# PSUM bank assignment for the second-half FFN transposes and the FFN product banks

A Trainium2 kernel in Tile, reviewed for correctness before it was run.

## The reference

~~~python
import math
import jax, jax.numpy as jnp
from jax import lax
import numpy as np
D_MODEL = 1024
BATCH = 1
SEQ = 1024
DEPTH = 1
CHUNK = 64
HEAD_DIM = 64
EPS = 1e-6
ROPE_THETA = 10000.0
A_HEADS = 4
A_LEFT_CHUNKS = 8
A_BAND = (A_LEFT_CHUNKS + 1) * CHUNK
REL_CLIP = 128
B_HEADS = 4
IDX_HEADS = 4
IDX_DIM = 64
TOPK_MAX = 256
Q_BLOCK = 128
C_WIDTH = 512
C_BLOCKS = 8
C_BLOCK_DIM = C_WIDTH // C_BLOCKS
C_CONV = 4
LRU_C = 8.0
N_BRANCH = 3
A_WIDTH = A_HEADS * HEAD_DIM
B_WIDTH = B_HEADS * HEAD_DIM
MIX_WIDTH = A_WIDTH + B_WIDTH + C_WIDTH
D_FF = -(-8 * D_MODEL // (3 * 256)) * 256
IN_SPLITS = (A_WIDTH, A_WIDTH, A_WIDTH,
             B_WIDTH, B_WIDTH, B_WIDTH,
             IDX_HEADS * IDX_DIM, IDX_DIM, IDX_HEADS,
             C_WIDTH, C_WIDTH,
             N_BRANCH * D_MODEL)
D_IN = sum(IN_SPLITS)
kernel_name = "hybrid_chunk_attn_dsa_rglru_gated"
def rms_norm(x, g):
    x32 = x.astype(jnp.float32)
    y = x32 * lax.rsqrt(jnp.mean(x32 * x32, axis=-1, keepdims=True) + EPS)
    return (y * g.astype(jnp.float32)).astype(x.dtype)
def rope_tables(seq):
    pos = jnp.arange(seq, dtype=jnp.float32)
    inv = 1.0 / (ROPE_THETA ** (jnp.arange(0, HEAD_DIM, 2, dtype=jnp.float32) / HEAD_DIM))
    ang = pos[:, None] * inv[None, :]
    ang = jnp.concatenate([ang, ang], axis=-1)
    return jnp.cos(ang), jnp.sin(ang)
def apply_rope(x, cos, sin):
    shape = (cos.shape[0],) + (1,) * (x.ndim - 3) + (cos.shape[1],)
    c, s = cos.reshape(shape), sin.reshape(shape)
    x32 = x.astype(jnp.float32)
    x1, x2 = jnp.split(x32, 2, axis=-1)
    rot = jnp.concatenate([-x2, x1], axis=-1)
    return (x32 * c + rot * s).astype(x.dtype)
def split_cols(z):
    offs, acc = [], 0
    for w in IN_SPLITS[:-1]:
        acc += w
        offs.append(acc)
    return jnp.split(z, offs, axis=-1)
def chunk_relpos_attention(q, k, v, rel_bias, rel_idx):
    b, s, h, d = q.shape
    n_c = s // CHUNK
    qc = q.reshape(b, n_c, CHUNK, h, d)
    pad = ((0, 0), (A_LEFT_CHUNKS, 0), (0, 0), (0, 0), (0, 0))
    kp = jnp.pad(k.reshape(b, n_c, CHUNK, h, d), pad)
    vp = jnp.pad(v.reshape(b, n_c, CHUNK, h, d), pad)
    kb = jnp.concatenate([kp[:, j:j + n_c] for j in range(A_LEFT_CHUNKS + 1)], axis=2)
    vb = jnp.concatenate([vp[:, j:j + n_c] for j in range(A_LEFT_CHUNKS + 1)], axis=2)
    sc = jnp.einsum('bcqhd,bckhd->bhcqk', qc, kb).astype(jnp.float32) * (d ** -0.5)
    bias = rel_bias.astype(jnp.float32)[:, rel_idx]
    sc = sc + bias[:, None]
    key_chunk = jnp.arange(n_c)[:, None] - A_LEFT_CHUNKS + jnp.arange(A_BAND)[None, :] // CHUNK
    valid = key_chunk >= 0
    sc = jnp.where(valid[None, None, :, None, :], sc, -jnp.inf)
    p = jax.nn.softmax(sc, axis=-1).astype(v.dtype)
    o = jnp.einsum('bhcqk,bckhd->bcqhd', p, vb)
    return o.reshape(b, s, h * d)
def indexer_sparse_attention(q, k, v, qi, ki, wi):
    b, s, h, d = q.shape
    topk = min(TOPK_MAX, s // 4)
    n_blk = s // Q_BLOCK
    key_chunk = jnp.arange(s) // CHUNK
    bidx = jnp.arange(b)[:, None, None]
    scale = d ** -0.5
    def to_blocks(t):
        return jnp.moveaxis(t.reshape((b, n_blk, Q_BLOCK) + t.shape[2:]), 1, 0)
    def block(args):
        blk, qb, qib, wib = args
        q_chunk = (blk * Q_BLOCK + jnp.arange(Q_BLOCK)) // CHUNK
        admissible = key_chunk[None, :] <= q_chunk[:, None]
        dots = jnp.einsum('bqhe,bse->bqhs', qib, ki).astype(jnp.float32)
        score = jnp.einsum('bqhs,bqh->bqs', jax.nn.relu(dots), wib.astype(jnp.float32))
        score = jnp.where(admissible[None], score, -jnp.inf)
        _, idx = lax.top_k(score, topk)
        sel_valid = (idx // CHUNK) <= q_chunk[None, :, None]
        ks = k[bidx, idx]
        vs = v[bidx, idx]
        att = jnp.einsum('bqhd,bqkhd->bhqk', qb, ks).astype(jnp.float32) * scale
        att = jnp.where(sel_valid[:, None], att, -jnp.inf)
        p = jax.nn.softmax(att, axis=-1).astype(v.dtype)
        return jnp.einsum('bhqk,bqkhd->bqhd', p, vs)
    out = lax.map(block, (jnp.arange(n_blk), to_blocks(q), to_blocks(qi), to_blocks(wi)))
    return jnp.moveaxis(out, 0, 1).reshape(b, s, h * d)
def rglru_branch(xc, yc, conv_w, conv_b, wa, ba, wx, bx, lam):
    b, s, c = xc.shape
    xp = jnp.pad(xc, ((0, 0), (C_CONV - 1, 0), (0, 0)))
    u = conv_b + sum(xp[:, j:j + s] * conv_w[j] for j in range(C_CONV))
    ub = u.reshape(b, s, C_BLOCKS, C_BLOCK_DIM)
    r = jax.nn.sigmoid(jnp.einsum('bsgi,gij->bsgj', ub, wa).reshape(b, s, c) + ba)
    i = jax.nn.sigmoid(jnp.einsum('bsgi,gij->bsgj', ub, wx).reshape(b, s, c) + bx)
    log_a = -LRU_C * r.astype(jnp.float32) * jax.nn.softplus(-lam.astype(jnp.float32))
    a = jnp.exp(log_a)
    gated_in = jnp.sqrt(-jnp.expm1(2.0 * log_a)) * (i * u).astype(jnp.float32)
    def combine(left, right):
        a1, b1 = left
        a2, b2 = right
        return a1 * a2, a2 * b1 + b2
    _, hs = lax.associative_scan(combine, (a, gated_in), axis=1)
    return hs.astype(xc.dtype) * jax.nn.gelu(yc)
def setup_inputs(seed: int = 0) -> dict:
    key = jax.random.key(seed)
    ks = jax.random.split(key, 20)
    f32 = jnp.float32
    nrm = lambda k, shp: jax.random.normal(k, shp, f32)
    x = nrm(ks[0], (BATCH, SEQ, D_MODEL))
    g_mix = 1.0 + 0.02 * nrm(ks[1], (DEPTH, D_MODEL))
    w_in = nrm(ks[2], (DEPTH, D_MODEL, D_IN)) * D_MODEL ** -0.5
    qk_gain_a = 1.0 + 0.02 * nrm(ks[3], (DEPTH, 2, HEAD_DIM))
    rel_bias = 0.1 * nrm(ks[4], (DEPTH, A_HEADS, 2 * REL_CLIP + 1))
    qk_gain_b = 1.0 + 0.02 * nrm(ks[5], (DEPTH, 2, HEAD_DIM))
    g_idx_k = 1.0 + 0.02 * nrm(ks[6], (DEPTH, IDX_DIM))
    conv_w = nrm(ks[7], (DEPTH, C_CONV, C_WIDTH)) * C_CONV ** -0.5
    conv_b = 0.01 * nrm(ks[8], (DEPTH, C_WIDTH))
    lru_wa = nrm(ks[9], (DEPTH, C_BLOCKS, C_BLOCK_DIM, C_BLOCK_DIM)) * C_BLOCK_DIM ** -0.5
    lru_ba = 0.01 * nrm(ks[10], (DEPTH, C_WIDTH))
    lru_wx = nrm(ks[11], (DEPTH, C_BLOCKS, C_BLOCK_DIM, C_BLOCK_DIM)) * C_BLOCK_DIM ** -0.5
    lru_bx = 0.01 * nrm(ks[12], (DEPTH, C_WIDTH))
    a_c = jax.random.uniform(ks[13], (DEPTH, C_WIDTH), f32, 0.9, 0.999)
    a0 = a_c ** (1.0 / LRU_C)
    lru_lambda = jnp.log(a0) - jnp.log1p(-a0)
    b_gate = 0.01 * nrm(ks[14], (DEPTH, N_BRANCH * D_MODEL))
    row_scale = jnp.concatenate([jnp.full((A_WIDTH,), A_WIDTH ** -0.5, f32),
                                 jnp.full((B_WIDTH,), B_WIDTH ** -0.5, f32),
                                 jnp.full((C_WIDTH,), C_WIDTH ** -0.5, f32)])
    w_branch = nrm(ks[15], (DEPTH, MIX_WIDTH, D_MODEL)) * row_scale[None, :, None]
    w_out = nrm(ks[16], (DEPTH, D_MODEL, D_MODEL)) * D_MODEL ** -0.5
    g_ffn = 1.0 + 0.02 * nrm(ks[17], (DEPTH, D_MODEL))
    w_ffn_in = nrm(ks[18], (DEPTH, D_MODEL, 2 * D_FF)) * D_MODEL ** -0.5
    w_ffn_out = nrm(ks[19], (DEPTH, D_FF, D_MODEL)) * D_FF ** -0.5
    return {"x": x, "g_mix": g_mix, "w_in": w_in, "qk_gain_a": qk_gain_a, "rel_bias": rel_bias,
            "qk_gain_b": qk_gain_b, "g_idx_k": g_idx_k, "conv_w": conv_w, "conv_b": conv_b,
            "lru_wa": lru_wa, "lru_ba": lru_ba, "lru_wx": lru_wx, "lru_bx": lru_bx,
            "lru_lambda": lru_lambda, "b_gate": b_gate, "w_branch": w_branch, "w_out": w_out,
            "g_ffn": g_ffn, "w_ffn_in": w_ffn_in, "w_ffn_out": w_ffn_out}
def reference(x, g_mix, w_in, qk_gain_a, rel_bias, qk_gain_b, g_idx_k, conv_w, conv_b,
              lru_wa, lru_ba, lru_wx, lru_bx, lru_lambda, b_gate, w_branch, w_out,
              g_ffn, w_ffn_in, w_ffn_out):
    b, s, _ = x.shape
    cos, sin = rope_tables(s)
    q_in_band = A_LEFT_CHUNKS * CHUNK + jnp.arange(CHUNK)
    rel_idx = jnp.clip(q_in_band[:, None] - jnp.arange(A_BAND)[None, :], -REL_CLIP, REL_CLIP) + REL_CLIP
    for l in range(DEPTH):
        h = rms_norm(x, g_mix[l])
        z = h @ w_in[l]
        aq, ak, av, bq, bk, bv, iq, ik, iw, cx, cy, gt = split_cols(z)
        hd = lambda t, n: t.reshape(b, s, n, HEAD_DIM)
        y_a = chunk_relpos_attention(rms_norm(hd(aq, A_HEADS), qk_gain_a[l, 0]),
                                     rms_norm(hd(ak, A_HEADS), qk_gain_a[l, 1]),
                                     hd(av, A_HEADS), rel_bias[l], rel_idx)
        q_b = apply_rope(rms_norm(hd(bq, B_HEADS), qk_gain_b[l, 0]), cos, sin)
        k_b = apply_rope(rms_norm(hd(bk, B_HEADS), qk_gain_b[l, 1]), cos, sin)
        q_i = apply_rope(iq.reshape(b, s, IDX_HEADS, IDX_DIM), cos, sin)
        k_i = apply_rope(rms_norm(ik, g_idx_k[l]), cos, sin)
        w_i = iw * (IDX_HEADS ** -0.5 * IDX_DIM ** -0.5)
        y_b = indexer_sparse_attention(q_b, k_b, hd(bv, B_HEADS), q_i, k_i, w_i)
        y_c = rglru_branch(cx, cy, conv_w[l], conv_b[l], lru_wa[l], lru_ba[l],
                           lru_wx[l], lru_bx[l], lru_lambda[l])
        gates = jax.nn.sigmoid(gt + b_gate[l]).reshape(b, s, N_BRANCH, D_MODEL)
        wb = w_branch[l]
        merged = (gates[:, :, 0] * (y_a @ wb[:A_WIDTH])
                  + gates[:, :, 1] * (y_b @ wb[A_WIDTH:A_WIDTH + B_WIDTH])
                  + gates[:, :, 2] * (y_c @ wb[A_WIDTH + B_WIDTH:]))
        x = x + merged @ w_out[l]
        gu = rms_norm(x, g_ffn[l]) @ w_ffn_in[l]
        g_, u_ = jnp.split(gu, 2, axis=-1)
        x = x + (jax.nn.silu(g_) * u_) @ w_ffn_out[l]
    return x
_drawn_inputs = setup_inputs
def setup_inputs(seed=0):
    import zlib
    import numpy as np
    out = dict(_drawn_inputs(seed))
    spreads = {}
    factors = {'g_mix': 4.817,
     'qk_gain_a': 8.0,
     'rel_bias': 8.0,
     'qk_gain_b': 8.0,
     'g_idx_k': 8.0,
     'conv_b': 2.882,
     'lru_ba': 40.019,
     'lru_bx': 39.357,
     'b_gate': 26.327,
     'g_ffn': 11.352}
    for name, (base, spread) in spreads.items():
        noise = np.random.default_rng([zlib.crc32(name.encode()), seed]).standard_normal(out[name].shape)
        drawn = base * np.exp(spread * noise) if base else spread * noise
        out[name] = __import__('jax').numpy.asarray(drawn.astype(out[name].dtype))
    for name, factor in factors.items():
        out[name] = (out[name] * factor).astype(out[name].dtype)
    return out
~~~

## The kernel before

This version deadlocked:

~~~text
DeadlockException: Deadlock detected!
Tile fb_15_9154 (needed by I-9155, InstDMACopy from kernel.py::1037) is waiting for a slot of tag 's44' of pool 'arena' (bufs=1); all of that tag's slots are held by fa_6_8862.
Tile fb_19_9286 (needed by I-9287, InstDMACopy from kernel.py::1037) is waiting for a slot of tag 's9' of pool 'arena' (bufs=1); all of that tag's slots are held by fa_10_8994.
Tile fw_16_8913 (needed by I-8914, InstActivation from kernel.py::86) is waiting for a slot of tag 's8' of pool 'arena' (bufs=1); all of that tag's slots are held by fwl_8_8785.
Tile fa_14_9119 (needed by I-9120, InstDMACopy from kernel.py::1011) is waiting for a slot of tag 's15' of pool 'arena' (bufs=1); all of that tag's slots are held by s34_9_8900.
Tile fwh_17_8996 (needed by I-8998, InstActivation from kernel.py::86) is waiting for a slot of tag 's5' of pool 'arena' (bufs=1); all of that tag's slots are held by fw_9_8788.
Tile B_8677 (needed by I-8678, InstMatmult from kernel.py::908) is waiting for a slot of tag 'B1' of pool 'ps2' (bufs=1); all of that tag's slots are held by B_8607.
Tile B_8684 (needed by I-8685, InstMatmult from kernel.py::908) is waiting for a slot of tag 'B2' of pool 'ps2' (bufs=1); all of that tag's slots are held by B_8642.
Tile hh_494_8760 (needed by I-8762, InstActivation from kernel.py::86) is waiting for a slot of tag 's11' of pool 'arena' (bufs=1); all of that tag's slots are held by xn_470_8523.
[cut]
~~~

Parts that the change does not touch are left out, as marked.

~~~python
from contextlib import ExitStack
import numpy as np
import concourse.bass as bass
import concourse.tile as tile
from concourse import mybir
from concourse._compat import with_exitstack
from concourse.masks import make_identity
F32 = mybir.dt.float32
F32R = mybir.dt.float32r
I32 = mybir.dt.int32
BF16 = mybir.dt.bfloat16
AF = mybir.ActivationFunctionType
OP = mybir.AluOpType
AX = mybir.AxisListType
PSUM = bass.MemoryType.PSUM
T = 1024
D = 1024
NT = 8
KD = 8
DFF = 2816
NF = DFF // 128
EPS = 1e-6
BIG = 1.0e30
TOPK = 256
W0AT = 1
BATCH = ((0, 2), (2, 2), (4, 4))
AHEAD = 4
NSLOT = 50
NRING = 7
NPAIR = 6
TILES = ((6, 3, 2, 4), (7, 5, 4))
ON_POOL = ('12', '21')
NPS = 0
YL = 3
ORDER = ("KAAGKKKAKKAKAKKKKKKAGGGAKKKKAYAKGGAGAKKKKKKKAKKKAZ"
         "AAAKKGKGZKKKKBCBGBCBCBCBBBZBBFBFBGGBBBBTTWFFWWFFWWW")
COL_AQ, COL_AK, COL_AV = 0, 256, 512
COL_BQ, COL_BK, COL_BV = 768, 1024, 1280
COL_IDX = 1536
COL_CX, COL_CY, COL_GT = 1860, 2372, 2884
SMALL = [("g_mix", 8), ("g_ffn", 8), ("conv_w", 16), ("conv_b", 4), ("bax", 8), ("lam", 4),
# ... lines 42 to 46 left out
NSMALL = _o
class Slots:
    of = {}
    def __init__(self, pool, slots):
        self.pool = pool
        self.free_list = list(slots)
        n = len(self.free_list)
        self.low = n
        self.n = 0
    def get(self, shape=(128, 1024), dtype=F32, name="w"):
# ... lines 57 to 59 left out
        t = self.pool.tile(list(shape), dtype, name=f"{name}_{self.n}", tag=f"s{i}", padded_shape=None)
# ... lines 61 to 67 left out
def hybrid_kernel(ctx: ExitStack, tc: tile.TileContext, x, small, cs, bias_a, lru_w, w_idx, w_zg, w_c, w_g, w_b,
                  w_o, w_fi, w_fo, out):
    nc = tc.nc
    V, S, G, PE = nc.vector, nc.scalar, nc.gpsimd, nc.tensor
    const = ctx.enter_context(tc.tile_pool(name="const", bufs=1))
    arena = ctx.enter_context(tc.tile_pool(name="arena", bufs=1))
    dram = ctx.enter_context(tc.tile_pool(name="dram", bufs=1, space=bass.MemoryType.DRAM))
    sl = Slots(arena, range(NRING, NSLOT))
    ring = Slots(arena, range(NRING))
    ident = const.tile([128, 128], F32, name="ident")
    make_identity(nc, ident)
    sm = const.tile([128, NSMALL], F32, name="sm")
    nc.sync.dma_start(sm, small)
    y_dram = [dram.tile([128, T], F32, name=f"yd{n}") for n in range(8)]
# ... lines 82 to 84 left out
    def split(raw, hi, lo, eng=None):
        S.activation(hi, raw, AF.Copy)
        (eng or V).tensor_tensor(lo, raw, hi.bitcast(F32), op=OP.subtract)
    def load_split(src, shape, name, sl=None, pin=False):
        sl = ring if sl is None else sl
        raw = sl.get(shape, F32, name + "r")
        ins = nc.sync.dma_start(raw, src)
        if pin:
            tc.keep_in_program_order(ins)
        hi = sl.get(shape, F32R, name + "h")
        lo = sl.get(shape, F32R, name + "l")
        split(raw, hi, lo)
        sl.free(raw)
# ... lines 98 to 102 left out
    def rsqrt(dst, src, n, scale, eng=None):
        E = G if eng is None else eng
        v = const.tile([128, n], F32, name="rs_v", tag=f"rsv{n}", bufs=2)
        y = const.tile([128, n], F32, name="rs_y", tag=f"rsy{n}", bufs=2)
        t = const.tile([128, n], F32, name="rs_t", tag=f"rst{n}", bufs=2)
# ... lines 108 to 110 left out
        for it in range(3):
            E.tensor_tensor(t, y, y, op=OP.mult)
            E.tensor_tensor(t, t, v, op=OP.mult)
            if E is V:
                V.scalar_tensor_tensor(dst if it == 2 else y, t, 1.5, y, op0=OP.add, op1=OP.mult)
            else:
                G.tensor_scalar(t, t, 1.5, None, op0=OP.add)
                G.tensor_tensor(dst if it == 2 else y, t, y, op=OP.mult)
    ps = tc.tile_pool(name="ps", bufs=1, space=PSUM)
    psum = ps.__enter__()
    def gbank(shape=(128, 512)):
        return psum.tile(list(shape), F32, name="G", tag="G", bufs=2)
    def sbank(shape=(128, 1024)):
        return psum.tile(list(shape), F32, name="S", tag="S", bufs=2)
    def tbank(shape=(128, 512)):
        return psum.tile(list(shape), F32, name="T", tag="T", bufs=2)
    ss_x = const.tile([128, NT], F32, name="ss_x")
    rs_x = const.tile([128, NT], F32, name="rs_x")
# ... lines 129 to 173 left out
    def bc(ap, n):
        a = list(ap.ap)
        return bass.AP(tensor=ap.tensor, offset=ap.offset, ap=[a[0], *a[1:-1], [0, n], a[-1]])
    LO, HI = slice(0, 64), slice(64, 128)
    def stack(p, e, o, scale=None):
        for dst, own, other in ((e, LO, HI), (o, HI, LO)):
            if scale is None:
                S.activation(dst[own], p[own], AF.Copy)
                V.tensor_sub(dst[other], p[own], dst[own].bitcast(F32))
# ... lines 183 to 186 left out
    def both(p, kh, kl, scale=None):
        for e, own in enumerate((LO, HI)):
            for half in (LO, HI):
                if scale is None:
                    S.activation(kh[e][half], p[own], AF.Copy)
                else:
                    S.activation(kh[e][half], p[own], AF.Copy, scale=scale[own])
            for half in (LO, HI):
                if scale is None:
                    V.tensor_sub(kl[e][half], p[own], kh[e][own].bitcast(F32))
                else:
# ... lines 198 to 208 left out
    iw = const.tile([128, NT, 4], F32, name="iw")
    qi = [sl.get((128, T), F32R, "qi") for _ in range(4)]
    kih, kil = sl.get((128, T), F32R, "kih"), sl.get((128, T), F32R, "kil")
    for g in range(2):
# ... lines 213 to 230 left out
        ssk = const.tile([128, 4], F32, name="ssk", bufs=2)
        V.tensor_reduce(ssk, sq, axis=AX.X, op=OP.add)
        rsk = const.tile([128, 4], F32, name="rsk", bufs=2)
# ... lines 234 to 297 left out
    def head_rstd(z):
        sq = sl.get((128, 16, 64), F32, "sq")
        S.activation(sq, z.rearrange("p t h d -> p (t h) d"), AF.Square)
        s16 = const.tile([128, 16], F32, name="s16", bufs=2)
        V.tensor_reduce(s16, sq, axis=AX.X, op=OP.add)
        r16 = const.tile([128, 16], F32, name="r16", bufs=2)
# ... lines 304 to 325 left out
    ga8 = const.tile([128, 1], F32, name="ga8")
# ... lines 327 to 346 left out
    def attention(i, b0, pr, qk, v, mask, yT, isB=False):
# ... lines 348 to 350 left out
        PT = []
        for e in range(2):
            h = 2 * pr + e
            sb = dots(sbank(), q[e][:, 128 * i:128 * i + 128], kh[e], kl[e], 128 * b0, w)
            P = sl.get((128, 1024), F32, "P")
            nm = const.tile([128, 1], F32, name="nm", bufs=4)
            V.tensor_tensor_reduce(P[:, 0:w], sb, mask(h), -1.0, 3.0e38, op0=OP.add,
                                   op1=OP.min, accum_out=nm)
            sm_ = const.tile([128, 1], F32, name="sum", bufs=4)
            S.activation(P[:, 0:w], P[:, 0:w], AF.Exp, bias=nm, scale=-1.0, accum_out=sm_)
            rc = const.tile([128, 1], F32, name="rc", bufs=4)
# ... lines 362 to 433 left out
    sp = const.tile([128, 4], F32, name="sp")
    softplus_neg(sp, smc("lam", 0, 4), 4)
    sp2 = const.tile([128, 4], F32, name="sp2")
    V.tensor_scalar(sp2, sp, 2.0, None, op0=OP.mult)
    spm4 = const.tile([128, 4], F32, name="spm4")
    V.tensor_scalar(spm4, sp, -4.0, None, op0=OP.mult)
    hb = const.tile([128, 32], F32, name="hb")
# ... lines 441 to 502 left out
    gq8 = const.tile([128, 64], F32, name="gq8")
    G.tensor_scalar(gq8, smc("gb", 0, 64), 0.125, None, op0=OP.mult)
    gk = smc("gb", 64, 64)
    def bm(ap, n):
        return ap[:, None, :].to_broadcast([128, n, ap.shape[-1]])
    def qk_B(gi, tabs):
        ws = z_group(gi)
# ... lines 510 to 544 left out
    nbig = const.tile([128, 1], F32, name="nbig")
    V.memset(nbig, -BIG)
    junk_v = const.tile([128, T], mybir.dt.uint8, name="junk_v")
    junk_s = const.tile([128, T], mybir.dt.int8, name="junk_s")
    class Chain:
# ... lines 550 to 567 left out
        def col(self, name, dt):
            if name not in self.tiles:
                self.tiles[name] = const.tile([128, len(self.every)], dt, name=name + self.eng)
# ... lines 571 to 629 left out
    def steps_topk():
        cv, cs = Chain("V", TILES[0], len(TILES[0])), Chain("S", TILES[1], 6 - len(TILES[0]))
        slots = [sl.get((128, 2 * T), BF16, "key") for _ in range(2)]
        keys, at = {}, [0, 0]
        for i in cv.tl:
            w = (i + 1) * 128
            n = 0 if at[0] + w <= 2 * T else 1
            keys[i] = slots[n][:, at[n]:at[n] + w]
            at[n] += w
            V.tensor_copy(keys[i], score[i].bitcast(BF16)[:, 1::2])
        junk = slots[1][:, at[1]:2 * T]
        for bit in range(31, -1, -1):
            cs.round(bit)
# ... lines 643 to 661 left out
    m2 = const.tile([128, 384], BF16, name="m2")
    m01 = const.tile([128, 256], BF16, name="m01")
# ... lines 664 to 681 left out
    g_dram = [dram.tile([128, T], F32, name=f"gd{n}") for n in range(24)]
    gates = list(range(24))
    def gate_bias(n):
        return hb[:, 8 + 8 * (n % 3) + n // 3:9 + 8 * (n % 3) + n // 3]
# ... lines 686 to 688 left out
            w = load_split_col(w_g[n], "wg")
            gt = ring.get((128, T), F32, "gate")
            for hf in range(2):
                p = z_col(w, hf)
                S.activation(gt[:, 512 * hf:512 * hf + 512], p, AF.Tanh, scale=0.5, bias=gate_bias(n))
            nc.gpsimd.dma_start(g_dram[n], gt)
            ring.free(gt, *w)
            yield
    tq = {}
    def steps_T():
        tmp = Slots(arena, sl.free_list[:4])
        sl.free_list = sl.free_list[4:]
        for kp in range(2):
            if kp:
                yield
            q = {}
            for nm, k0, half in (("12", 0, 1), ("11", 0, 0), ("22", 4, 1), ("21", 4, 0)):
                q[nm] = tmp.get((128, 2, 512), F32, "tq")
                for i in range(2):
                    hi, lo = (a[:, 512 * half:512 * half + 512].bitcast(F32) for a in hT[k0 + 2 * kp + i])
                    E = (G if nm in ON_POOL else V)
                    E.tensor_tensor(q[nm][:, i], hi, lo, op=OP.add)
            V.tensor_sub(q["11"], q["12"], q["11"])
            (G if "T3" in ON_POOL else V).tensor_tensor(q["12"], q["22"], q["12"], op=OP.subtract)
            V.tensor_sub(q["22"], q["22"], q["11"])
            (G if "T4" in ON_POOL else V).tensor_tensor(q["21"], q["21"], q["22"], op=OP.subtract)
            for name, src in (("T2", "22"), ("T3", "12"), ("T1", "11"), ("T4", "21")):
                tq[name, kp] = (sl.get((128, 2, 512), F32R, "tqh"), sl.get((128, 2, 512), F32R, "tql"))
                split(q[src], *tq[name, kp], G if name == "T1" else V)
                tmp.free(q[src])
        ring.free_list += sl.free_list + tmp.free_list
        sl.free_list = []
        p1_from[0] = ring
        yield
    nb_ = [0]
    def mbank():
        nb_[0] += 1
        return (gbank, tbank, sbank)[nb_[0] // 2 % 3]()[:, 0:512]
    p1, p1_from = {}, [sl]
    def quarter(name, k):
        if name in ("11", "21"):
            return (a[:, 0:512] for a in hT[k + 4 * (name == "21")])
        if name == "22":
            return (a[:, 512:1024] for a in hT[k + 4])
        return (a[:, k % 2] for a in tq[name, k // 2])
    def g_prod(w, i, name, bank_=None):
        p = (bank_ or mbank)()
        for k in range(4):
            mm3(p, w[0][:, i, k], w[1][:, i, k], *quarter(name, k), k == 0, k == 3)
        return p
    def split_g(raw, n, pool, eng=None):
        if n == 1:
            t = pool.get((128, 2, 4, 128), F32R, "gw")
            split(raw, t[:, 0:1], t[:, 1:2], eng)
            return t[:, 0:1], t[:, 1:2], t
        hi, lo = pool.get((128, n, 4, 128), F32R, "gwh"), pool.get((128, n, 4, 128), F32R, "gwl")
        split(raw, hi, lo, eng)
        return hi, lo, hi, lo
    def load_g(n, pool):
        a = pool.get((128, 2, 4, 128), F32, "ga")
        nc.sync.dma_start(a.rearrange("p h k c -> p (h k) c"), w_g[n])
        return a
    def gate_out(n, hf, t):
        S.activation(t, t, AF.Tanh, scale=0.5, bias=gate_bias(n))
        nc.gpsimd.dma_start(g_dram[n][:, 512 * hf:512 * hf + 512], t)
    def steps_F():
        for j in range(NPAIR):
            a = load_g(gf[2 * j], ring)
            w = split_g(a, 2, ring)
            ring.free(a)
            if j % 2 == 0:
                pair = p1_from[0].get((128, 2, 512), F32, "p1")
            x = pair[:, j % 2]
            p1[j] = x, pair
            y = ring.get((128, 512), F32, "gy")
            S.activation(x, g_prod(w, 0, "11", gbank), AF.Copy)
            V.tensor_add(y, x, g_prod(w, 1, "21", gbank))
            gate_out(gf[2 * j], 0, y)
            ring.free(*w[2:], y)
            yield
    def steps_W():
        for j in range(NPAIR):
            a = load_g(gf[2 * j], ring)
            b = load_g(gf[2 * j + 1], ring)
            s12 = ring.get((128, 2, 4, 128), F32, "s12")
            s34 = ring.get((128, 2, 4, 128), F32, "s34")
            G.tensor_tensor(s12[:, 0], b[:, 0], b[:, 1], op=OP.add)
            G.tensor_tensor(s12[:, 1], s12[:, 0], a[:, 0], op=OP.subtract)
            G.tensor_tensor(s34[:, 1], a[:, 1], s12[:, 1], op=OP.subtract)
            G.tensor_tensor(s34[:, 0], a[:, 0], b[:, 0], op=OP.subtract)
            w4 = split_g(s34[:, 1:2], 1, ring)
            w12 = split_g(s12, 2, ring)
            w3 = split_g(s34[:, 0:1], 1, ring)
            w22 = split_g(b[:, 1:2], 1, ring)
            ring.free(a, b, s12, s34)
            x, pair = p1[j]
            xy_ = ring.get((128, 2, 512), F32, "gxy")
            u, y = xy_[:, 0], xy_[:, 1]
            S.activation(y, g_prod(w4, 0, "22"), AF.Copy)
            V.tensor_add(x, x, g_prod(w12, 1, "T2"))
            V.tensor_add(u, x, g_prod(w3, 0, "T3"))
            p5 = g_prod(w12, 0, "T1")
            V.tensor_add(x, x, p5)
            G.tensor_tensor(x, x, y, op=OP.add)
            V.tensor_add(y, u, p5)
            V.tensor_add(u, u, g_prod(w22, 0, "T4"))
            for w in (w4, w12, w3, w22):
                ring.free(*w[2:])
            gate_out(gf[2 * j], 1, x)
            gate_out(gf[2 * j + 1], 0, u)
            gate_out(gf[2 * j + 1], 1, y)
            ring.free(xy_)
            if j % 2 or j == NPAIR - 1:
                ring.free(pair)
            yield
    gf = gates[24 - 2 * NPAIR:]
    st = {"A": steps_A(), "B": steps_B(), "C": steps_C(), "G": steps_G(), "Z": steps_zB(), "K": steps_topk(),
          "Y": steps_zA(), "T": steps_T(), "F": steps_F(), "W": steps_W()}
    for ch in ORDER:
        next(st[ch])
    for q in st.values():
        assert next(q, None) is None
    rl = ring.free_list
    for hi, lo in hT:
        sl.free(hi, lo)
    hl = sl.free_list
    ring.free_list = rl[:4] + hl[:YL] + rl[4:11 - YL]
    sl.free_list = hl[YL:]
    for name in ("T2", "T3", "T1", "T4"):
        if name == "T4":
            sl.free_list += rl[11 - YL:]
        for kp in range(2):
            sl.free(*tq[name, kp])
    wb = load_split(w_b[0], (128, KD, 128), "wb", pin=True)
    yT = {}
    def load_gate(n):
        gt = sl.get((128, T), F32, "gl")
        tc.keep_in_program_order(nc.sync.dma_start(gt, g_dram[n]))
        return gt
    g0 = {}
    for b, ns in ((2, (4, 5, 6, 7)), (0, (0, 1)), (1, (2, 3))):
        for n in ns:
            yT[n] = load_split(y_dram[n], (128, T), "y", sl, True)
        g0[b] = load_gate(b)
    M = [[None, None] for _ in range(4)]
    def load_wo(q):
        w = [sl.get((128, 2, 512), F32, "wo") for _ in range(2)]
        for kp in range(2):
            tc.keep_in_program_order(nc.sync.dma_start(w[kp], w_o[q, :, 2 * kp:2 * kp + 2]))
        return w
    def comb(dst, a, op, b, eng=G):
        for o, x_, y_ in zip(dst, a, b):
            eng.tensor_tensor(o, x_, y_, op=op)
    def o_split(a, w):
        r = []
        for src, pool in ((a, sl), (w, ring)):
            for kp in range(2):
                hi, lo = pool.get((128, 2, 512), F32R, "oh"), pool.get((128, 2, 512), F32R, "ol")
                split(src[kp], hi, lo)
                r.append((hi, lo))
        return r
    for ot in range(8):
        if ot:
            wb = load_split(w_b[ot], (128, KD, 128), "wb", pin=True)
        if ot % 2 == 0:
            for hf in range(2):
                M[ot // 2][hf] = sl.get((128, 2, 512), F32, "m")
        if ot == 4:
            b11, b12 = load_wo(0), load_wo(1)
            A11 = [M[kp][1] for kp in range(2)]
            nxt = [o_split(A11, b11)]
        if ot == 6:
            ts = [sl.get((128, 2, 512), F32, "t") for _ in range(2)]
            comb(ts, b12, OP.subtract, b11)
            sl.free(*b11)
        for q, (b, ks) in enumerate(((2, (4, 5, 6, 7)), (0, (0, 1)), (1, (2, 3)))):
            gt = load_gate(3 * ot + b) if ot else g0[b]
            mt = sl.get((128, T), F32, "mt") if q else None
            for hf in range(2):
                c = slice(512 * hf, 512 * hf + 512)
                m = M[ot // 2][hf][:, ot % 2]
                p = mbank()
                for k in ks:
                    mm3(p, wb[0][:, k], wb[1][:, k], yT[k][0][:, c], yT[k][1][:, c], k == ks[0], k == ks[-1])
                V.scalar_tensor_tensor(mt[:, c] if q else m, gt[:, c], 1.0, p, op0=OP.add, op1=OP.mult)
                if q:
                    V.tensor_add(m, m, mt[:, c])
            if q:
                sl.free(mt)
            sl.free(gt)
        ring.free(*wb)
    for n in range(8):
        sl.free(*yT[n])
    ring.free_list += [sl.free_list.pop(0) for _ in range(1)]
    x2 = []
    for t in range(NT):
        xt = sl.get((128, D), F32, "x2")
        tc.keep_in_program_order(nc.sync.dma_start(xt, x[128 * t:128 * t + 128, :]))
        x2.append(xt)
    x2_dram = [dram.tile([128, D], F32, name=f"x2d{t}") for t in range(NT)]
    hb_ = {}
    ss2 = const.tile([128, NT], F32, name="ss2")
    rs2 = const.tile([128, NT], F32, name="rs2")
    def norm2(g):
        xn = []
        for t in range(4 * g, 4 * g + 4):
            j = sl.get((128, D), F32, "xn")
            S.activation(j, x2[t], AF.Square, accum_out=ss2[:, t:t + 1])
            rsqrt(rs2[:, t:t + 1], ss2[:, t:t + 1], 1, 1.0 / D, V)
            V.tensor_scalar(j, x2[t], rs2[:, t:t + 1], None, op0=OP.mult)
            nc.gpsimd.dma_start(x2_dram[t], x2[t])
            sl.free(x2[t])
            xn.append(j)
        return xn
    def evac2(xn, kp, at=None):
        raw = sl.get((128, 2, 512), F32, "h2r")
        for k in (2 * kp, 2 * kp + 1):
            p = bank((128, 4, 128), None if at is None else (at + k) % 4)
            for j in range(4):
                PE.transpose(p[:, j], xn[j][:, 128 * k:128 * k + 128], ident)
            S.activation(raw[:, k % 2], p.rearrange("p a b -> p (a b)"), AF.Copy, scale=smc("g_ffn", k))
        return raw
    def keep(name, g, raw):
        hb_[name, g] = (sl.get((128, 2, 512), F32R, "hh"), sl.get((128, 2, 512), F32R, "hl"))
        split(raw, *hb_[name, g])
    def trans2_first(xn):
        raws = [evac2(xn, kp, 0) for kp in range(4)]
        sl.free(*xn)
        for g in range(2):
            keep("11", g, raws[g])
            keep("21", g, raws[2 + g])
        return raws
    def trans2_second(xn, raws):
        pairs = [(evac2(xn, g), evac2(xn, 2 + g)) for g in range(2)]
        sl.free(*xn)
        for g in range(2):
            b11, b21 = raws[g], raws[2 + g]
            b12, b22 = pairs[g]
            t2 = sl.get((128, 2, 512), F32, "t2")
            V.tensor_sub(b11, b12, b11)
            G.tensor_tensor(b12, b22, b12, op=OP.subtract)
            V.tensor_sub(t2, b22, b11)
            G.tensor_tensor(b21, b21, t2, op=OP.subtract)
            for name, r in (("T2", t2), ("T3", b12), ("T1", b11), ("22", b22), ("T4", b21)):
                keep(name, g, r)
                sl.free(r)
    b22, b21 = load_wo(3), load_wo(2)
    A12, A21, A22 = ([M[kp + d][h] for kp in range(2)] for h, d in ((1, 2), (0, 0), (0, 2)))
    ss = [sl.get((128, 2, 512), F32, "s") for _ in range(2)]
    def o_prep(n):
        if n == "5":
            comb(ss, A21, OP.add, A22, V)
        elif n == "6":
            comb(ts, b22, OP.subtract, ts)
            comb(ss, ss, OP.subtract, A11, V)
        elif n == "4":
            comb(ts, ts, OP.subtract, b21)
        elif n == "7":
            comb(b12, b22, OP.subtract, b12)
            comb(A21, A11, OP.subtract, A21)
        elif n == "3":
            comb(ss, A12, OP.subtract, ss)
        r = o_split(*{"5": (ss, ts), "6": (ss, ts), "4": (A22, ts), "7": (A21, b12), "2": (A12, b21), "3": (ss, b22)}[n])
        for f in {"4": (A22, ts), "7": (A11, A21, b12), "3": (A12, ss, b21, b22)}.get(n, ()):
            sl.free(*f)
        return r
    adds = {"1": ((1, 0, 1),), "5": ((1, 1, 1), (0, 1, 1)), "6": ((1, 1, 1),), "4": ((0, 0, -1),),
            "7": ((0, 0, 1), (0, 1, 1)), "2": ((1, 0, 1),), "3": ((1, 1, 1),)}
    order = "1564723"
    nxt.append(o_prep("5"))
    ps.__exit__(None, None, None)
    ps = tc.tile_pool(name="ps2", bufs=1, space=PSUM)
    psum = ps.__enter__()
    nb_ = [0]
    def bank(shape=(128, 512), at=None):
        i = nb_[0] % 8 if at is None else at
        nb_[0] += at is None
        return psum.tile(list(shape), F32, name="B", tag=f"B{i}")
    for s_, n in enumerate(order):
        while len(nxt) < min(2 if s_ < 3 else 3, 7 - s_):
            nxt.append(o_prep(order[s_ + len(nxt)]))
        cur = nxt.pop(0)
        if n == "1":
            X = [bank(at=t) for t in range(4)]
        for t in range(4):
            if n in "167":
                p = X[t]
            else:
                p = bank(at=4 + t)
            c = slice(128 * t, 128 * t + 128)
            for k in range(4):
                (ah, al), (wh, wl) = cur[k // 2], cur[2 + k // 2]
                mm3(p, ah[:, k % 2, c], al[:, k % 2, c], wh[:, k % 2], wl[:, k % 2], k == 0 and n not in "67", k == 3,
                    skip_group_check=True)
            for h, ch, sign in adds[n]:
                xs = x2[4 * h + t][:, 512 * ch:512 * ch + 512]
                V.scalar_tensor_tensor(xs, p, 0.5 * sign, xs, op0=OP.mult, op1=OP.add)
        for i, q in enumerate(cur):
            (ring if i > 1 else sl).free(*q)
        if n == "7":
            xn = norm2(0)
            raws2 = trans2_first(xn)
    xn = norm2(1)
    early, late = ring.free_list[:4], ring.free_list[4:]
    more = [sl.free_list.pop(0) for _ in range(14 - len(early) - len(late))]
    rw = Slots(arena, early[:2] + late[:6])
    rr = Slots(arena, early[2:] + more + late[6:])
    NH = NF // 2
    seq = [NH * f + kk for kk in range(NH) for f in range(2)]
    fw, gx, xb = {}, {}, {}
    pair_dram = [[dram.tile([128, 2, 512], F32, name=f"pd{m}_{kk}") for kk in range(NH)] for m in range(3)]
    s4_dram = [dram.tile([128, 2, 512], F32, name=f"s4d{q}") for q in range((NH + 1) // 2)]
    def split_w(raw, n):
        if n == 1:
            t = rw.get((128, 2, 4, 128), F32R, "fw")
            split(raw, t[:, 0:1], t[:, 1:2])
            return t[:, 0:1], t[:, 1:2], t
        hi, lo = rw.get((128, n, 4, 128), F32R, "fwh"), rw.get((128, n, 4, 128), F32R, "fwl")
        split(raw, hi, lo)
        return hi, lo, hi, lo
    def load_a(j):
        a = rr.get((128, 2, 4, 128), F32, "fa")
        nc.sync.dma_start(a.rearrange("p h k c -> p (h k) c"), w_fi[j, 0])
        fw[j] = (a, split_w(a, 2))
    def prod(w, i, name, p, first=True, last=True):
        for k in range(4):
            hi, lo = hb_[name, k // 2]
            mm3(p, w[0][:, i, k], w[1][:, i, k], hi[:, k % 2], lo[:, k % 2], k == 0 and first, k == 3,
                skip_group_check=True)
        return p
    nx_, ny_ = [0], [0]
    def xbank():
        nx_[0] += 1
        return bank(at=nx_[0] % 3)
    def ybank():
        ny_[0] += 1
        return bank(at=3 + ny_[0] % 5)
    def ffn_first(j):
        load_a(j)
        g = gx[j] = sl.get((128, 2, 512), F32, "gx")
        w = fw[j][1]
        xb[j] = prod(w, 0, "11", xbank())
        S.activation(g[:, 0], xb[j], AF.Copy)
        V.tensor_add(g[:, 0], g[:, 0], prod(w, 1, "21", ybank()))
        rw.free(*w[2:])
    def ffn_rest(j):
        a = fw[j][0]
        b = rr.get((128, 2, 4, 128), F32, "fb")
        nc.sync.dma_start(b.rearrange("p h k c -> p (h k) c"), w_fi[j, 1])
        s12 = rr.get((128, 2, 4, 128), F32, "s12")
        s34 = rr.get((128, 2, 4, 128), F32, "s34")
        G.tensor_tensor(s12[:, 0], b[:, 0], b[:, 1], op=OP.add)
        G.tensor_tensor(s12[:, 1], s12[:, 0], a[:, 0], op=OP.subtract)
        G.tensor_tensor(s34[:, 0], a[:, 0], b[:, 0], op=OP.subtract)
        G.tensor_tensor(s34[:, 1], a[:, 1], s12[:, 1], op=OP.subtract)
        w12 = split_w(s12, 2)
        w34 = split_w(s34, 2)
        w22 = split_w(b[:, 1:2], 1)
        rr.free(a, b, s12, s34)
        f, kk = j // NH, j % NH
        if f == 0:
            act[0], act[1] = (sl.get((128, 2, 512), F32, "act") for _ in range(2))
        g, x = gx[j], xb[j]
        a0, a1 = act[0][:, f], act[1][:, f]
        prod(w12, 1, "T2", x, False)
        S.activation(g[:, 1], x, AF.Copy)
        p5 = prod(w12, 0, "T1", ybank())
        S.activation(a1, p5, AF.Copy)
        gate(g[:, 0])
        prod(w34, 0, "T3", x, False)
        V.tensor_add(a1, a1, x)
        prod(w34, 1, "22", p5, False)
        V.tensor_add(g[:, 1], g[:, 1], p5)
        gate(g[:, 1])
        prod(w22, 0, "T4", x, False)
        V.tensor_mul(a0, g[:, 0], x)
        V.tensor_mul(a1, a1, g[:, 1])
        for w in (w12, w34, w22):
            rw.free(*w[2:])
        sl.free(g)
        if f == 0:
            return
        (a11, a12), (a21, a22) = ((act[h][:, 0], act[h][:, 1]) for h in range(2))
        s = sl.get((128, 2, 512), F32, "ss")
        if kk % 2 == 0:
            act["s4"] = sl.get((128, 2, 512), F32, "s4")
        s4 = act["s4"]
        nc.gpsimd.dma_start(pair_dram[0][kk], act[0])
        V.tensor_add(s[:, 0], a21, a22)
        V.tensor_sub(s[:, 1], s[:, 0], a11)
        V.tensor_sub(a21, a11, a21)
        V.tensor_sub(s4[:, kk % 2], a12, s[:, 1])
        nc.gpsimd.dma_start(pair_dram[1][kk], s)
        nc.gpsimd.dma_start(pair_dram[2][kk], act[1])
        sl.free(act[0], act[1], s)
        if kk % 2 or kk == NH - 1:
            n = kk % 2 + 1
            nc.gpsimd.dma_start(s4_dram[kk // 2][:, 0:n], s4[:, 0:n])
            sl.free(s4)
    act = {}
    def gate(t):
        S.activation(t, t, AF.Silu)
    for n in range(2):
        ffn_first(seq[n])
    trans2_second(xn, raws2)
    for n in range(NF):
        ffn_rest(seq[n])
        if n + 2 < NF:
            ffn_first(seq[n + 2])
        if n + 3 == NF:
            fore, sl.free_list = sl.free_list, []
            for nm in ("11", "21"):
                for g in range(2):
                    sl.free(*hb_.pop((nm, g)))
            sl.free_list, fore = fore, sl.free_list
    for pair in hb_.values():
        sl.free(*pair)
    ring = Slots(arena, fore + rw.free_list + rr.free_list + sl.free_list[:9])
    sl.free_list = sl.free_list[9:]
    def load(t, src):
        tc.keep_in_program_order(nc.sync.dma_start(t, src))
        return t
    def split_pair(raw, n=2):
        if n == 1:
            t = ring.get((128, 2, 512), F32R, "fo")
            split(raw, t[:, 0:1], t[:, 1:2])
            return t[:, 0:1], t[:, 1:2], t
        hi, lo = ring.get((128, 2, 512), F32R, "foh"), ring.get((128, 2, 512), F32R, "fol")
        split(raw, hi, lo)
        return hi, lo, hi, lo
    xr, b34 = [], {}
    def load_x(t):
        xr.append(load(sl.get((128, D), F32, "xr"), x2_dram[t]))
    def split_act(m, kk):
        raw = load(ring.get((128, 2, 512), F32, "fa"), pair_dram[m][kk])
        a = split_pair(raw)
        ring.free(raw)
        return a
    def weights(kk, q):
        return load(ring.get((128, 2, 512), F32, "fw"), w_fo[kk, :, q:q + 2])
    def prep1(kk):
        B = weights(kk, 0)
        a = split_act(0, kk)
        if kk > 2:
            load_x(kk - 3)
        w = split_pair(B)
        ring.free(B)
        return a, w
    def prep2(kk):
        B = ring.get((128, 512), F32, "fw")
        load(B, w_fo[kk, :, 1])
        b34[kk] = load(sl.get((128, 2, 512), F32, "fw2"), w_fo[kk, :, 2:4])
        a = split_act(1, kk)
        ts = ring.get((128, 2, 512), F32, "T12")
        V.tensor_sub(ts[:, 0], b34[kk][:, 0], B)
        V.tensor_sub(ts[:, 1], b34[kk][:, 1], ts[:, 0])
        w = split_pair(ts)
        ring.free(ts, B)
        return a, w
    def prep3(kk):
        B = weights(kk, 0)
        a = split_act(2, kk)
        ts = ring.get((128, 2, 512), F32, "T34")
        V.tensor_sub(ts[:, 0], b34[kk][:, 1], b34[kk][:, 0])
        V.tensor_add(ts[:, 1], ts[:, 0], B[:, 1])
        V.tensor_sub(ts[:, 1], ts[:, 1], B[:, 0])
        w = split_pair(ts)
        ring.free(ts, B)
        return a, w
    def prep4(kk):
        if kk % 2 == 0:
            s4[0] = load(ring.get((128, 2, 512), F32, "fa"), s4_dram[kk // 2])
        a = split_pair(s4[0][:, kk % 2:kk % 2 + 1], 1)
        if kk % 2 or kk == NH - 1:
            ring.free(s4[0])
        w = split_pair(b34[kk][:, 1:2], 1)
        sl.free(b34[kk])
        return a, w
    s4 = [None]
    plan = [
        (prep1, ((0, 0, 1), (1, 1, 0))),
        (prep2, ((0, 1, 1), (1, 0, 0))),
        (prep3, ((0, 0, 0), (1, 1, 1))),
        (prep4, ((1, 0, 0),)),
    ]
    steps = [(m, kk) for m in range(4) for kk in range(NH)]
    ready = []
    def prepare(s):
        if s < len(steps):
            m, kk = steps[s]
            ready.append(plan[m][0](kk))
    def quad(h, t, c):
        return xr[4 * h + t][:, 512 * c:512 * c + 512]
    def add_bank(p, h, t, c, sign=1.0):
        o = quad(h, t, c)
        V.scalar_tensor_tensor(o, p, sign, o, op0=OP.mult, op1=OP.add)
    def store(h, t, c, eng):
        r = 128 * (4 * h + t)
        eng.dma_start(out[r:r + 128, 512 * c:512 * c + 512], quad(h, t, c))
    def after(m, b, t, p):
        if m == 0:
            add_bank(p, 0, t, 0)
            if b == 1:
                store(0, t, 0, nc.scalar)
        elif m == 1 and b == 0:
            add_bank(p, 0, t, 1)
        elif m == 1:
            tmp = ring.get((128, 512), F32, "pt")
            S.activation(tmp, p, AF.Copy)
            for h in range(2):
                V.tensor_add(quad(h, t, 1), quad(h, t, 1), tmp)
            ring.free(tmp)
        elif m == 2 and b == 1:
            add_bank(p, 1, t, 0, -1.0)
        elif m == 2:
            add_bank(p, 1, t, 0)
            store(1, t, 0, nc.scalar)
            add_bank(p, 1, t, 1)
            store(1, t, 1, nc.scalar)
        else:
            add_bank(p, 0, t, 1)
            store(0, t, 1, nc.sync)
    def products(ops, m, kk, b, i, j, t):
        a, w = ops
        c = slice(128 * t, 128 * t + 128)
        mm3(banks[b][t], a[0][:, i, c], a[1][:, i, c], w[0][:, j], w[1][:, j], kk == 0 and (b == 1 or m == 0),
            kk == NH - 1, skip_group_check=True)
    for s in range(AHEAD):
        prepare(s)
    banks = [None, None]
    LATE = 4
    for s, (m, kk) in enumerate(steps):
        prepare(s + AHEAD)
        if m == 3 and kk > NH - LATE:
            continue
        prods = plan[m][1]
        for b, i, j in (prods[::-1] if m == 2 and kk == NH - 1 else prods):
            if kk == 0 and (b == 1 or m == 0):
                banks[b] = [bank(at=4 * b + t) for t in range(4)]
            if m == 3 and kk == NH - LATE:
                for t in range(4):
# ... lines 1230 to 1244 left out
_INV = np.array([
# ... lines 1246 to 1294 left out
_ARGS = ["x", "small", "cs", "bias_a", "lru_w", "w_idx", "w_zg", "w_c", "w_g", "w_b", "w_o", "w_fi", "w_fo"]
def kernel(**inputs):
# ... lines 1297 to 1301 left out
    for name in _ARGS:
        a = np.ascontiguousarray(laid[name])
        arrays["in_" + name] = a
        args.append(nc.dram_tensor("in_" + name, a.shape, mybir.dt.from_np(a.dtype), kind="ExternalInput").ap())
    args.append(nc.dram_tensor("out_y", (T, D), F32, kind="ExternalOutput").ap())
# ... lines 1307 to 1311 left out
~~~

## The change

The FFN begins its first two weight groups, which need only the first 512 tokens, before the second 512 tokens are transposed, so that the tensor engine stays busy. The first accumulator of each group stays in banks 0 to 2 until its later products arrive. The second-half transposes now take their banks from the same rotating set, 3 to 7, that serves the short-lived FFN products. `bank` becomes a plain lookup by index, without its own round-robin counter.

~~~diff
--- before.py
+++ after.py
@@ -885,9 +885,9 @@
         xt = sl.get((128, D), F32, "x2")
         tc.keep_in_program_order(nc.sync.dma_start(xt, x[128 * t:128 * t + 128, :]))
         x2.append(xt)
     x2_dram = [dram.tile([128, D], F32, name=f"x2d{t}") for t in range(NT)]
-    hb_ = {}
+    hb_, ny_ = {}, [0]
     ss2 = const.tile([128, NT], F32, name="ss2")
     rs2 = const.tile([128, NT], F32, name="rs2")
     def norm2(g):
         xn = []
@@ -899,12 +899,15 @@
             nc.gpsimd.dma_start(x2_dram[t], x2[t])
             sl.free(x2[t])
             xn.append(j)
         return xn
+    def ybank(shape=(128, 512)):
+        ny_[0] += 1
+        return bank(shape, 3 + ny_[0] % 5)
     def evac2(xn, kp, at=None):
         raw = sl.get((128, 2, 512), F32, "h2r")
         for k in (2 * kp, 2 * kp + 1):
-            p = bank((128, 4, 128), None if at is None else (at + k) % 4)
+            p = bank((128, 4, 128), (at + k) % 4) if at is not None else ybank((128, 4, 128))
             for j in range(4):
                 PE.transpose(p[:, j], xn[j][:, 128 * k:128 * k + 128], ident)
             S.activation(raw[:, k % 2], p.rearrange("p a b -> p (a b)"), AF.Copy, scale=smc("g_ffn", k))
         return raw
@@ -959,12 +962,10 @@
     ps.__exit__(None, None, None)
     ps = tc.tile_pool(name="ps2", bufs=1, space=PSUM)
     psum = ps.__enter__()
     nb_ = [0]
-    def bank(shape=(128, 512), at=None):
-        i = nb_[0] % 8 if at is None else at
-        nb_[0] += at is None
-        return psum.tile(list(shape), F32, name="B", tag=f"B{i}")
+    def bank(shape=(128, 512), at=0):
+        return psum.tile(list(shape), F32, name="B", tag=f"B{at}")
     for s_, n in enumerate(order):
         while len(nxt) < min(2 if s_ < 3 else 3, 7 - s_):
             nxt.append(o_prep(order[s_ + len(nxt)]))
         cur = nxt.pop(0)
@@ -1015,15 +1016,12 @@
             hi, lo = hb_[name, k // 2]
             mm3(p, w[0][:, i, k], w[1][:, i, k], hi[:, k % 2], lo[:, k % 2], k == 0 and first, k == 3,
                 skip_group_check=True)
         return p
-    nx_, ny_ = [0], [0]
+    nx_ = [0]
     def xbank():
         nx_[0] += 1
         return bank(at=nx_[0] % 3)
-    def ybank():
-        ny_[0] += 1
-        return bank(at=3 + ny_[0] % 5)
     def ffn_first(j):
         load_a(j)
         g = gx[j] = sl.get((128, 2, 512), F32, "gx")
         w = fw[j][1]
~~~

## The check

The check is the build for the chip, then a run in the instruction-level simulator with its race detector on. The run must end, and the outputs must be finite and agree with the reference within bounds. The ways it can end:

A. it passes
B. a data race: two accesses to the same memory (SBUF, PSUM or DRAM) that nothing orders, a PSUM bank conflict among them
C. a semaphore race: a wait that different increments can meet, or an increment or clear that is not ordered with a wait and can change what the wait sees
D. deadlock or hang: instructions wait on each other for ever, whether the build finds the cycle, the simulator stops, or the run times out
E. NaN or inf turns up in an output or on the way
F. wrong values: finite, but they differ from the reference by more than the check allows
G. a read of memory that was never written or still holds another tile's data, or an access out of bounds
H. the build refuses the kernel: no space, an operand or instruction that the hardware rules do not allow, or a check of the builder such as low-precision accumulation
I. the chip stops the program with an error

## The review, before the run

**Cause of the earlier deadlock.** `ffn_first(seq[0])` and `ffn_first(seq[1])` run before `trans2_second`. Each keeps `xb[j] = prod(w, 0, "11", xbank())` until `ffn_rest(j)`. With `nx_` at 1 and 2, these are tags B1 and B2.

The old `evac2(xn, kp)` used `nb_[0] % 8`, so its second and third transposes asked for B1 and B2. The holders are released only after `prod(w12, 1, "T2", x, False)` and later products. Those need `hb_["T2", g]`, which `trans2_second` itself makes. This cycle matches the two PSUM lines of the message.

**Banks after the change, with numbers.**
- First `ffn_first`: x in B1, `ny_`=1 gives B4. Second: x in B2, `ny_`=2 gives B5.
- `trans2_second` makes four `evac2` calls of two banks each, `ny_`=3..10: B6, B7, B3, B4, B5, B6, B7, B3. Each is filled by four transposes and read by `S.activation(raw[:, k % 2], ...)` before its tag recurs. None is B0 to B2.
- `ffn_rest(0)`: `p5` takes `ny_`=11, B4. It lives until `V.tensor_add(g[:, 1], g[:, 1], p5)`, with no other `ybank` call in between.
- `ffn_first(seq[2])` takes x in B0, and `ffn_first(seq[3])` takes B1, after `ffn_rest(0)` has last read B1. At most two x banks are pending when a third is requested.

**Earlier users of the tags.** `X` holds B0 to B3 through products 1, 6 and 7. `trans2_first` uses `(at + k) % 4` only after 7. Products 2 and 3 use `bank(at=4 + t)` and are read in the same trip. The last stage creates `bank(at=4 * b + t)` after every `ffn_rest`.

**Accumulation bits.** An x bank is started by `k == 0 and first` and later continued with `first=False`. Transposes now touch other banks only, so no start can clear its written-bits. By the Trainium skill's page "PSUM — Partial Sum Buffer", a start clears bits only in its own 2 KiB bank. A bank reused after a transpose begins with a starting product, or with another transpose.

**Names and shapes.** `ybank` and `evac2` close over `bank`, which is assigned before the first `trans2_first` call. `ny_` is created once, and the later reset is gone. `(128, 4, 128)` and `(128, 512)` fp32 both fill one bank, and B0 to B3 already mixed them. The conditional in `evac2` keeps `at=0` on the fixed-bank path because it tests `is not None`.

**Default `at=0`.** Any remaining `bank()` without an index would now always take B0. Every visible call gives an index. Lines 1230 to 1244 are not shown, but the surrounding code uses `banks[b][t]` there.

**Arena slots.** The change does not alter any `get` or `free`. In the region, each `free` follows the last access in code order: `rw.free(*w[2:])` after the products, `rr.free(a, b, s12, s34)` after the splits, `sl.free(*xn)` after the transposes. Code order is therefore a feasible schedule. The earlier failure came from the scheduler, after tracing, so the free lists did not run out.

**Data order.** `ffn_first` reads only "11" and "21", kept by `trans2_first`. The other five operands are kept before the first `ffn_rest`. `raws2` stays allocated until `trans2_second` frees it.

**Numerics.** The arithmetic is unchanged. The split products and the top-k stage are outside the edit, and their agreement with the reference cannot be confirmed from the deadlocked build.

**Least trusted place.** The overlap of `xbank` and `ybank` around `trans2_second` deserves the least trust, then the cut part of the deadlock list, which could hide a second cycle. The bank count closes the first.

Chances: A 0.88, B 0.01, C 0.01, D 0.04, E 0.01, F 0.03, G 0.01, H 0.01, I 0.00

Forecast: A

## The result

The version produced NaN or inf.

~~~text
NonfiniteError: s4d5_8599 has 65536 nan elements, 50%
~~~

## The repair

A later version passed the same check. Against the failing version:

~~~diff
--- before.py
+++ after.py
@@ -1149,19 +1149,21 @@
         ts = ring.get((128, 2, 512), F32, "T34")
         V.tensor_sub(ts[:, 0], b34[kk][:, 1], b34[kk][:, 0])
         V.tensor_add(ts[:, 1], ts[:, 0], B[:, 1])
         V.tensor_sub(ts[:, 1], ts[:, 1], B[:, 0])
         w = split_pair(ts)
         ring.free(ts, B)
         return a, w
     def prep4(kk):
         if kk % 2 == 0:
-            s4[0] = load(ring.get((128, 2, 512), F32, "fa"), s4_dram[kk // 2])
+            s4[0] = ring.get((128, 2, 512), F32, "fa")
+            n = min(2, NH - kk)
+            load(s4[0][:, 0:n], s4_dram[kk // 2][:, 0:n])
         a = split_pair(s4[0][:, kk % 2:kk % 2 + 1], 1)
         if kk % 2 or kk == NH - 1:
             ring.free(s4[0])
         w = split_pair(b34[kk][:, 1:2], 1)
         sl.free(b34[kk])
         return a, w
     s4 = [None]
     plan = [
         (prep1, ((0, 0, 1), (1, 1, 0))),
~~~

## Why

**The fault.** The last `s4_dram` tile is written by half and read whole. The two sides are in `ffn_rest` and `prep4`, and the diff under review touches neither.

**The write.** `NF` is 2816 // 128 = 22, so `NH = NF // 2` is 11, an odd number. `s4_dram` holds `(NH + 1) // 2` = 6 tiles, `s4d0` to `s4d5`, each `[128, 2, 512]`. `ffn_rest` puts one half-tile per `kk` into `s4[:, kk % 2]` and stores with `n = kk % 2 + 1` and `nc.gpsimd.dma_start(s4_dram[kk // 2][:, 0:n], s4[:, 0:n])`.

For `kk` = 1, 3, 5, 7, 9 the store has `n` = 2 and fills tiles 0 to 4. The last store comes at `kk` = 10 through `kk == NH - 1`. There `kk // 2` is 5 and `n` is 1, so only `s4d5[:, 0:1]` is written. No other store printed names `s4_dram`.

**The read.** `prep4` loads on even `kk`, without a width: `s4[0] = load(ring.get((128, 2, 512), F32, "fa"), s4_dram[kk // 2])`. At `kk` = 10 this copies all of `s4d5`, including `[:, 1]`, which still holds the simulator's NaN fill.

**The number.** A tile has 128 × 2 × 512 = 131072 elements, and half of that is 65536. This is exactly the message: `s4d5_8599 has 65536 nan elements, 50%`. The tile named is the only one that the odd `NH` leaves half empty.

**Why it shows only now.** The previous version deadlocked at build, so its data movement never ran. Its `ffn_rest` and `prep4` have the same lines. The bank change did its work, since the build now ends and a run reports about data. It exposed an older fault.

**The repair.** The new lines are `n = min(2, NH - kk)` and `load(s4[0][:, 0:n], s4_dram[kk // 2][:, 0:n])`. For `kk` = 0 to 8 even, `n` is 2. For `kk` = 10 it is 1, which matches the store.

The second half of that SBUF tile then stays unwritten, and nothing reads it. `split_pair(s4[0][:, kk % 2:kk % 2 + 1], 1)` takes `[:, 0:1]` at `kk` = 10, and the plan for `prep4` uses index 0 only. `s4[0] = ring.get(...)` only separates the allocation from the load. The other lines of that hunk are context.

This removes the read of unwritten memory rather than hiding it. It changes no computed value, because the NaN half was never an operand of the split. The repaired version passed the same check with this as its only difference. `s4d5[:, 1]` is still never stored there, so the wide load set off the error, not the mere content of the tile.

**Not settled.** The message does not name the instruction, so the load is identified by the arithmetic and by the repair.

## On a chip

The code shown points to no harm on a chip: the wide load would copy whatever bytes lie in the unwritten DRAM half into a half-tile that `prep4` does not use at `kk` = 10, at the cost of some DMA traffic. This rests on the code, not on a chip run; the simulator objects because it fills unwritten memory with NaN.

## The review in hindsight

The bank count was right: the second cycle that the review feared did not appear, and the build ended. The miss lies in the range of the search. The review wrote "The arithmetic is unchanged. The split products and the top-k stage are outside the edit, and their agreement with the reference cannot be confirmed from the deadlocked build."

It saw that the earlier build proved nothing about values, yet it gave E and G one percent each and A 88. It took unedited code as sound although no run shown had ever executed it. Its data-order paragraph followed `hb_` and `raws2` and stopped at the FFN operands. It did not pair the stores to `pair_dram` and `s4_dram` with the loads of the last stage.

Both sides are printed. The store carries `0:n` with a special case for `kk == NH - 1`; the load in `prep4` carries no width. Putting `NH` = 11 into `n = kk % 2 + 1` at `kk` = 10 gives 1 of 2 halves written, against 2 of 2 read.

## What to carry to other kernels

When a change cures a failure at build, the code that could not run before may be untested, so review it as new and not only the edited lines. For each DRAM scratch tile, compare the region stored with the region loaded on the last trip, above all where an odd count is grouped in pairs. Where a store has a special case for its tail, check that the load has the same one or that the rest is written elsewhere, even if the surplus is never used, since the simulator fills unwritten memory with NaN and such a load can stop the run.
